# A change to a kernel

A Trainium2 kernel in raw Bass. Each change is traced through the code before it is run; then its result is given, and at the end why.

## The inputs

From the reference program:

~~~python
D_MODEL = 1024
BATCH = 1
SEQ = 1024
DEPTH = 1
DEC_BATCH = 1
DEC_SEQ = 32
PAST_LEN = 128
CHUNK = 64
D_POOL = 512
N_POOL_GROUPS = 4
POOL_GROUP = D_POOL // N_POOL_GROUPS
POOL_WINDOWS = (2, 4, 8, 16)
POOL_HIST = max(POOL_WINDOWS) - 1
D_CONV = 512
CONV_WIDTH = 31
CONV_HIST = CONV_WIDTH - 1
N_EXPERT_GROUPS = 4
EXPERTS_PER_GROUP = 8
TOP_K_INNER = 2
D_EXPERT = 256
IN_COLS = D_POOL + 2 * D_CONV + 2 * D_MODEL
RMS_EPS = 1e-6
LN_EPS = 1e-5
kernel_name = "gated_pool_conformer_hiermoe_stream"
_drawn_inputs = setup_inputs
def setup_inputs(seed: int = 0) -> dict:
    key = jax.random.key(seed)
    ks = jax.random.split(key, 24)
    n = lambda k, s, sc: jax.random.normal(k, s, jnp.float32) * sc
    G, E, F = N_EXPERT_GROUPS, EXPERTS_PER_GROUP, D_EXPERT
    return {
        'x_prompt': n(ks[0], (BATCH, SEQ, D_MODEL), 1.0),
        'x_sample': n(ks[1], (DEC_BATCH, DEC_SEQ, D_MODEL), 1.0),
        'state_pool': n(ks[2], (DEPTH, DEC_BATCH, POOL_HIST, D_POOL), 1.0),
        'state_conv': n(ks[3], (DEPTH, DEC_BATCH, CONV_HIST, D_CONV), 0.5),
        'g_mix': 1.0 + n(ks[4], (DEPTH, D_MODEL), 0.05),
        'w_in': n(ks[5], (DEPTH, D_MODEL, IN_COLS), D_MODEL ** -0.5),
        'w_pool_grp': n(ks[6], (DEPTH, N_POOL_GROUPS, POOL_GROUP, POOL_GROUP), POOL_GROUP ** -0.5),
        'pool_scale': 1.0 + n(ks[7], (DEPTH, D_POOL), 0.1),
        'w_pool_out': n(ks[8], (DEPTH, D_POOL, D_MODEL), D_POOL ** -0.5),
        'w_dw': n(ks[9], (DEPTH, CONV_WIDTH, D_CONV), CONV_WIDTH ** -0.5),
        'b_dw': n(ks[10], (DEPTH, D_CONV), 0.02),
        'ln_g': 1.0 + n(ks[11], (DEPTH, D_CONV), 0.05),
        'ln_b': n(ks[12], (DEPTH, D_CONV), 0.02),
        'w_conv_out': n(ks[13], (DEPTH, D_CONV, D_MODEL), D_CONV ** -0.5),
        'w_out': n(ks[14], (DEPTH, D_MODEL, D_MODEL), D_MODEL ** -0.5),
        'g_ffn': 1.0 + n(ks[15], (DEPTH, D_MODEL), 0.05),
        'w_rg': n(ks[16], (DEPTH, D_MODEL, G), D_MODEL ** -0.5),
        'b_rg': n(ks[17], (DEPTH, G), 0.01),
        'w_re': n(ks[18], (DEPTH, D_MODEL, G * E), D_MODEL ** -0.5),
        'b_re': n(ks[19], (DEPTH, G * E), 0.01),
        'w_gate': n(ks[20], (DEPTH, G, E, D_MODEL, F), D_MODEL ** -0.5),
        'w_up': n(ks[21], (DEPTH, G, E, D_MODEL, F), D_MODEL ** -0.5),
        'w_down': n(ks[22], (DEPTH, G, E, F, D_MODEL), F ** -0.5),
        'g_final': 1.0 + n(ks[23], (D_MODEL,), 0.05),
    }
def setup_inputs(seed=0):
    import zlib
    import numpy as np
    out = dict(_drawn_inputs(seed))
    spreads = {}
    factors = {'ln_b': 4.574, 'b_re': 3.455, 'b_rg': 5.94}
    for name, (base, spread) in spreads.items():
        noise = np.random.default_rng([zlib.crc32(name.encode()), seed]).standard_normal(out[name].shape)
        drawn = base * np.exp(spread * noise) if base else spread * noise
        out[name] = __import__('jax').numpy.asarray(drawn.astype(out[name].dtype))
    for name, factor in factors.items():
        out[name] = (out[name] * factor).astype(out[name].dtype)
    return out
~~~

## The kernel

This version passes the check below. Parts that the changes do not touch are left out, as marked.

~~~python
from contextlib import ExitStack
import concourse.bass as bass
from concourse import mybir
ACT = mybir.ActivationFunctionType
ALU = mybir.AluOpType
AX = mybir.AxisListType
F32 = mybir.dt.float32
F32R = mybir.dt.float32r
BF16 = mybir.dt.bfloat16
U32 = mybir.dt.uint32
I32 = mybir.dt.int32
P = 128
D = 1024
KD = D // P
# ... lines 15 to 17 left out
T = SEQ + DEC
# ... lines 19 to 21 left out
CH = T // 3
CHUNKS = 3
D_POOL = 512
D_CONV = 512
GR = D_POOL // P
PH = 15
CW = 31
HIST = CW - 1
UW = PH + SEQ + PH + DEC
VW = HIST + SEQ + HIST + DEC
CWID = SEQ + HIST + DEC
G = 4
E = 8
GE = G * E
F = 256
KF = F // P
NR = G + GE
CAP = 104
# ... lines 40 to 47 stand in the diff
EARLY = 6
BATCHES = ((0, EARLY), (EARLY, TILES))
WIDE = max(b - a for a, b in BATCHES)
RMS_EPS = 1e-6
LN_EPS = 1e-5
def build(nc, I, O):
    with ExitStack() as ctx:
        def sem(name):
            return ctx.enter_context(nc.semaphore(name))
        cursor = [16512]
        def region(nbytes):
            o = cursor[0]
            cursor[0] += (nbytes + 31) // 32 * 32
            assert cursor[0] <= 229344, cursor
            return o
        def at(name, shape, dt, offset):
            return nc.alloc_sbuf_tensor_at(name, shape, dt, offset=offset)
        def small(name, shape, dt=F32):
# ... lines 66 to 73 left out
        r_yp = region(2 * GR * T * 4)
        r_w = region(6 * KD * P * 4)
        r_s = region(2 * T * 4)
# ... lines 77 to 86 left out
        xs = at("xs", [P, XS, D], F32, r_yp)
        xn = at("xn", [P, XN, D], F32, r_yp + XS * D * 4)
        g_mix_b = at("g_mix_b", [P, D], F32, r_yp + (XS + XN) * D * 4)
        squares = at("squares", [P, D], F32, r_s)
        first_root = at("first_root", [P, 1], F32, r_s + 2 * D * 4)
        r_x = r_m + 30304
        W_AT = [(r_w + s * 4096, r_w + 12288 + s * 4096) for s in range(3)] + [(r_x, r_s + 4096)]
        w_raw = [at(f"w_raw{s}", [P, KD, P], F32, a) for s, (a, b) in enumerate(W_AT)]
        w_lo = [at(f"w_lo{s}", [P, KD, P], F32R, a) for s, (a, b) in enumerate(W_AT)]
        w_hi = [at(f"w_hi{s}", [P, KD, P], F32R, b) for s, (a, b) in enumerate(W_AT)]
# ... lines 97 to 103 left out
        assert 2 * UW * 4 <= 8704 and r_win + 8704 + T * 4 <= r_x
        d_hi = at("d_hi", [P, GR, T], F32R, r_yp)
        d_lo = at("d_lo", [P, GR, T], F32R, r_yp + GR * T * 4)
        y_hi = at("y_hi", [P, GR, T], F32R, r_yp)
        y_lo = at("y_lo", [P, GR, T], F32R, r_yp + GR * T * 4)
# ... lines 109 to 112 left out
        S = at("S", [P, 2, T], F32, r_s)
# ... lines 114 to 116 left out
        ln_pairs = at("ln_pairs", [P, 2, 2, LN_W], F32, r_s)
        ln_total = at("ln_total", [P, 2, LN_W], F32, r_s + 16 * LN_W)
        assert 24 * LN_W <= 2 * T * 4
        xr = at("xr", [P, 2, 512], F32, r_s)
        WO_AT = [[r_yp + q * 2 * T * 4 for q in range(4)], [r_uv + q * 8192 for q in range(4)]]
        wo_raw = [[at(f"wo_raw{h}{q}", [P, 2, 512], F32, o) for q, o in enumerate(WO_AT[h])] for h in range(2)]
        wo_lo = [[at(f"wo_lo{h}{q}", [P, 2, 512], F32R, o) for q, o in enumerate(WO_AT[h])] for h in range(2)]
        wo_hi = [[at(f"wo_hi{h}{q}", [P, 2, 512], F32R, o + 4096) for q, o in enumerate(WO_AT[h])] for h in range(2)]
        Gc = [at(f"Gc{j}", [P, T], F32, r_yp + (2 + j) * T * 4) for j in range(6)] + [S[:, 0, :], S[:, 1, :]]
# ... lines 126 to 136 left out
        h2 = at("h2", [P, 2, D], F32, r_w)
        h2T = at("h2T", [P, 2, KD, P], F32, r_w + 8192)
        g_ffn_b = at("g_ffn_b", [P, D], F32, r_w + 16384)
        w_r = at("w_r", [P, KD, NR], F32, r_w + 20480)
        b_r = at("b_r", [P, NR], F32, r_w + 21632)
        L = at("L", [P, TILES, NR], F32, r_w + 21792)
        squares2 = at("squares2", [P, D], F32, r_s + 4096)
# ... lines 144 to 168 left out
        assert cur[0] <= r_wo + 4096
        N9 = [P, TILES]
        nmax = const("nmax", [P, 1], start=r_s + 8192)
        np_f = const("np_f", [P, 1])
        swap = const("swap", N9)
        assert cur[0] <= r_s + 8448
        tg = const("tg", [P, WIDE, G], start=r_w + 23104)
        gm = const("gm", [P, WIDE])
        best = const("best", [P, TILES, E])
        at_best = const("at_best", [P, TILES, E], U32)
        pair = const("pair", [P, 2, WIDE])
        g_col = const("g_col", [P, KD])
        assert cur[0] <= r_w + 24576
        Ek = const("Ek", [P, 2, TILES, GE], start=r_yp + 28320)
        A = const("A", [P, TILES, GE], BF16)
        tmp = const("tmp", [P, 2, WIDE, GE])
        assert cur[0] <= r_yp + 32768
        slot_f = const("slot_f", [P, CAP], start=r_yp + 32768)
        rank = const("rank", [P, 2, TILES])
        gmax = const("gmax", N9)
        dg = const("dg", [P, TILES, G])
        zsum = const("zsum", N9)
        ex = const("ex", N9)
        den = const("den", N9)
        ge8 = const("ge8", [P, PASSES - 1])
        assert cur[0] <= r_yp + 33792
        slot_rows = const("slot_rows", [P, 2, TILES, 2, GE], BF16, start=r_uv + 32768)
        assert cur[0] <= r_yp
        w_off = [r_yp, r_h, r_h + 24576, r_uv]
        wgu = [at(f"wgu{u}", [P, 2, KD, F], F32, w_off[u]) for u in range(WB)]
# ... lines 199 to 210 stand in the diff
        act_out = at("act_out", [P, F], F32, r_w + 1024)
        AT_hi = at("AT_hi", [P, KF, P], F32R, r_w + 2048)
        AT_lo = at("AT_lo", [P, KF, P], F32R, r_w + 3072)
        end_AT = [at("end_AT_hi", [P, KF, P], F32R, r_h + 57344), at("end_AT_lo", [P, KF, P], F32R, r_h + 58368)]
        wdn_hi = [at("wdn_hi0", [P, D], F32R, r_w + 20480), at("wdn_hi1", [P, D], F32R, r_w + 12288)]
        end_hi = [at(f"end_hi{c}", [P, D], F32R, r_h + 49152 + c * 4096) for c in range(KF)]
        wdn_lo = [at(f"wdn_lo{u}", [P, KF, D], F32R, w_off[u] + 16384) for u in range(WB)]
        FIRST_AT = [r_yp + t * 4096 for t in range(4)] + [r_h + t * 4096 for t in range(4)] + [r_yp + 16384]
        SECOND_AT = [r_uv + t * 4096 for t in range(TILES - 1)] + [r_w + 4096]
        yy = [[at(f"yy{k}{t}", [P, D], F32, (FIRST_AT, SECOND_AT)[k][t]) for t in range(TILES)] for k in range(2)]
        wts = const("wts", [P, TILES, 2], start=r_h + 65536)
        g_idx = const("g_idx", [P, GE])
        wrap = const("wrap", [P, GE])
        found = const("found", [P, GE])
        s_idx = const("s_idx", [P, GE])
        g_now = const("g_now", [P, 4], U32)
        s_now = const("s_now", [P, WB], U32)
        np_i = const("np_i", [P, 2], I32)
        share = const("share", [P, TILES, 2])
        assert cur[0] <= r_m
        g_fin_b = at("g_fin_b", [P, D], F32, r_h + 61440)
        sq3 = at("sq3", [P, 2, D], F32, r_s)
        half_sums = at("half_sums", [P, 2], F32, r_s + 8192)
# ... lines 234 to 237 left out
        ps = ctx.enter_context(nc.psum_tensor("ps", [P, 8, 512], F32))
# ... lines 239 to 269 left out
        s_tail = sem("s_tail")
# ... lines 271 to 324 left out
        s_tx = sem("s_tx")
        s_xtA = sem("s_xtA")
        s_xtD = sem("s_xtD")
# ... lines 328 to 331 left out
        s_dnhi = sem("s_dnhi")
        s_dnlo = sem("s_dnlo")
        s_down = sem("s_down")
        s_yA = sem("s_yA")
        s_yD = sem("s_yD")
# ... lines 337 to 355 left out
        s_ys = [sem(f"s_ys{u}") for u in range(WB)]
# ... lines 357 to 363 left out
        def wait(eng, s, v):
            if not isinstance(v, int) or v > 0:
                eng.wait_ge(s, v)
# ... lines 367 to 388 left out
        def first(it):
            return isinstance(it, int) and it == 0
        def last(i, u):
            return isinstance(i, int) and i == GE // WB - 1 and u == WB - 1
        def ending(i, u):
            return isinstance(i, int) and i == GE // WB - 1 and u >= WB - 2
# ... lines 395 to 418 left out
        AT_PANEL = {p: m for m, p in enumerate(PANELS)}
# ... lines 420 to 428 left out
        EV_A = {p: i + 1 for i, p in enumerate(ev_A)}
        EV_D = {p: i + 1 for i, p in enumerate(ev_D)}
# ... lines 431 to 452 left out
        LAST_CO = NPAN - 1
        w_po_v = I["w_pool_out"][0].rearrange("(k p) m -> p k m", p=P)
        w_co_v = I["w_conv_out"][0].rearrange("(k p) m -> p k m", p=P)
        w_out_v = I["w_out"][0].rearrange("(k p) m -> p k m", p=P)
        M_TILES = [(0, 2), (2, 5), (5, TILES - 1)]
        def by_tile(j, a, b):
            return M[:, j, a * P:b * P].rearrange("p (t c) -> p t c", c=P)
        def m_ready(t):
            return KD - 1 + next(c + 1 for c in range(CHUNKS) if t < M_TILES[c][1] or c == CHUNKS - 1)
        TAIL = [8, 1, 3, 5, 0, 2, 4, 6, 7]
        SECOND_ORDER = [8, 1, 3, 0, 5, 2, 4, 6, 7]
        LN_PIECES = [(a, min(LN_W, CWID - a)) for a in range(0, CWID, LN_W)]
        END = TAIL[-1]
        ADDED = [t for t in TAIL[:-1] if t not in SUMMED]
        FIRST_ADDS = ADDED + [END]
        LEFT, RIGHT = slice(0, 512), slice(512, 1024)
        def total(t, n):
            return ps[:, t:t + 2, :].rearrange("p h d -> p (h d)") if t in SUMMED else x1[0:n, t, :]
# ... lines 471 to 477 stand in the diff
        RANK_BANK = (7, 3)
        FIND_BANK, FIND_AGAIN = 2, 4
        @block.sync
        def _(sp):
            def panel_load(m):
                s, K = slot_of(m), depth(m)
                if m > FIRST:
                    sp.wait_ge(s_mm, mm_count(slot_before(m), 2))
                sp.dma_start(w_raw[s][:, 0:K], panel_source(m)).then_inc(s_w[s], 16)
            def wo_load(h, q):
                sp.dma_start(wo_raw[h][q][:], w_out_v[:, 2 * q:2 * q + 2, h * 512:(h + 1) * 512]).then_inc(s_wo[h][q], 16)
            def residual_load(n):
                h, t = divmod(n, TILES)
                src, rows = x_rows(t)
                sp.dma_start(xr[0:rows, n % 2, :], src[:, h * 512:(h + 1) * 512]).then_inc(s_xr[n % 2], 16)
            for t in range(TILES):
                src, n = x_rows(t)
                if t >= XS:
# ... lines 496 to 501 left out
                if t == 5:
                    for q, v in enumerate(("b_dw", "ln_g", "ln_b", "pool_scale")):
# ... lines 504 to 548 left out
            def load(e, it, u, which, wait_used=True):
                parts = ((gate_v, wgu[u][:, 0], s_gp, PAIRS), (up_v, wgu[u][:, 1], s_gp, PAIRS), (down_v, wdn[u][:], s_down, 1))
                for n, (src, dst, s_used, each) in enumerate(parts):
                    if n not in which:
                        continue
                    if wait_used:
                        wait(sp, s_used, (it - WB + 1) * each)
                    s1 = src[e] if isinstance(e, int) else src[bass.ds(e, 1)].rearrange("a p k f -> (a p) k f")
# ... lines 557 to 559 left out
            for n in range(2 * TILES):
# ... lines 561 to 564 left out
                if h == 1 and t >= 2:
                    h2_store(t - 2)
                    for u, part in EARLY_LOADS[t]:
                        sp.wait_ge(s_o, TILES + 3 * u)
                        load(u * E, 0, u, (part,), False)
            h2_store(TILES - 2)
            load(2 * E, 0, 2, (2,), False)
            h2_store(TILES - 1)
            sp.wait_ge(s_o, 2 * TILES)
            load((WB - 1) * E, 0, WB - 1, (0, 1, 2), False)
            sp.wait_ge(s_sC, 2)
            for q, of in enumerate(("prompt", "sample")):
                sp.dma_start(O["new_conv_" + of][0, 0], ends_out[0:HIST, q, :]).then_inc(s_tail, 16)
                sp.dma_start(O["new_pool_" + of][0, 0], ends_out[HIST:HIST + PH, q, :]).then_inc(s_tail, 16)
            sp.wait_ge(s_xg[0], 16)
            for u in range(WB):
                load(u * E + 1, WB + u, u, (0, 1))
                if u > 0:
                    load((u - 1) * E + 1, WB + u - 1, u - 1, (2,))
            with sp.Fori(2, GE // WB) as i:
                for u in range(WB):
                    it = i * WB + u
                    load(u * E + i, it, u, (0, 1))
                    if u > 0:
                        load((u - 1) * E + i, it - 1, u - 1, (2,))
                    else:
                        load((WB - 1) * E + i - 1, it - 1, WB - 1, (2,))
# ... lines 592 to 595 left out
            with sp.If(n_pass > 1):
                with sp.Fori(1, n_pass) as p:
                    with sp.Fori(0, GE // WB) as i:
                        for u in range(WB):
                            load(u * E + i, p * GE + i * WB + u, u, (0, 1, 2))
# ... lines 601 to 603 left out
            for u in range(WB):
                sp.wait_ge(s_ys[u], more * (16 * (GE // WB)) + 16 * (GE // WB - 1))
            for t in range(4):
                rows_back(0, t, s_yf)
            sp.wait_ge(s_tx, n_pass * (2 * GE))
# ... lines 609 to 611 left out
            for u in range(WB):
                sp.wait_ge(s_ys[u], n_pass * (16 * (GE // WB)))
            for t in SECOND_ORDER:
                rows_back(1, t, s_yy[t])
            for i, t in enumerate(TAIL[:-1]):
                store(i, t)
            for h, cols in enumerate((LEFT, RIGHT)):
# ... lines 619 to 621 left out
            sp.wait_ge(s_tail, 64)
        @block.gpsimd
        def _(pool):
# ... lines 625 to 670 left out
            def x1_times_g(t, h):
                n = P if t < TILES - 1 else LAST
                pool.wait_ge(s_res, h * TILES + t + 1)
                cols = slice(h * 512, (h + 1) * 512)
# ... lines 675 to 706 left out
            def scatter(p, i, u):
                it = p * GE + i * WB + u
                pool.wait_ge(s_yA, it + 1)
                pool.wait_ge(s_yD, it + 1)
                pool.reg_add(s_bound, pool.zero_reg, 2 * T - 1)
                pool.indirect_dma_start(out=YK, out_offset=bass.IndirectOffsetOnAxis(ap=s_now[0:CAP, u:u + 1], axis=0),
                                        in_=Y[u][0:CAP, :], in_offset=None,
                                        bounds_check=s_bound, oob_is_err=False).then_inc(s_ys[u], 16)
# ... lines 715 to 733 left out
        def _(act):
            def h_hi_copy(t):
                n = P if t < TILES - 1 else LAST
                act.wait_ge(s_xT, t + 1)
                for q in range(2):
                    a = act.activation(h_hi[:, 4 * q:4 * q + 4, t * P:t * P + n], turned(t, q, n), ACT.Copy)
                a.then_inc(s_hhi, 1)
            def split_hi(m):
                s, K = slot_of(m), depth(m)
                act.wait_ge(s_w[s], 16 * load_count(m))
                act.activation(w_hi[s][:, 0:K], w_raw[s][:, 0:K], ACT.Copy).then_inc(s_whi, 1)
# ... lines 745 to 751 left out
            for t in range(TILES):
# ... lines 753 to 760 left out
                if t == 6:
                    act.wait_ge(s_ident, 2)
                    grow(V, 0, 0, 0, HIST, ACT.Copy)
                if t == 8:
                    grow(U, GR - 1, 2, 0, PH, ACT.Copy)
                    grow(V, 0, 0, 1, HIST, ACT.Copy)
# ... lines 767 to 777 left out
            act.activation(grp_hi[:], grp_raw[:], ACT.Copy).then_inc(s_grphi, 1)
            grow(U, GR - 1, 2, 1, PH, ACT.Copy)
            grow(V, 0, 0, 2, HIST, ACT.Sigmoid)
            grow(U, GR - 1, 2, 2, PH, ACT.Copy)
            def diff_hi(n):
                g = GR - 1 - n
                act.wait_ge(s_diff, n + 1)
                act.activation(d_hi[:, g, :], diff[:], ACT.Copy).then_inc(s_dhi, 1)
            def group_hi(i):
                g, c = GRP[i]
                act.wait_ge(s_grp, i + 1)
                act.activation(y_hi[:, g, c * CH:(c + 1) * CH], ps[:, 6 + i % 2, 0:CH], ACT.Copy,
# ... lines 790 to 793 left out
            def evict(m, c):
# ... lines 795 to 797 left out
                elif kind == "u":
                    grow(U, j, m, c, PH, ACT.Copy)
# ... lines 800 to 807 left out
            def ln_square(p):
                a, w = LN_PIECES[p]
                act.wait_ge(s_cen, p + 1)
                wait(act, s_qsum, p)
                act.activation(ln_sq[:, :, 0:w], C[:, :, a:a + w], ACT.Square).then_inc(s_csq, 1)
            def ln_root(p):
                w = LN_PIECES[p][1]
                act.wait_ge(s_var, p + 1)
                wait(act, s_norm, p)
# ... lines 817 to 826 left out
            def m_hi(j):
                act.wait_ge(s_madd, 3 * (j + 1))
                act.activation(m_parts[:, 0, j], by_tile(j, 0, TILES - 1), ACT.Copy)
                act.activation(m_parts_end[:, 0, j], M[:, j, FULL:T], ACT.Copy).then_inc(s_mhi, 1)
            def wo_split_hi(h, q):
                act.wait_ge(s_wo[h][q], 16)
                act.activation(wo_hi[h][q][:], wo_raw[h][q][:], ACT.Copy).then_inc(s_wohi, 1)
# ... lines 834 to 882 left out
            for c in range(CHUNKS):
                act.wait_ge(s_madd, 3 * (KD - 1) + c + 1)
                a, b = M_TILES[c]
                op = act.activation(m_parts[:, 0, KD - 1, a:b], by_tile(KD - 1, a, b), ACT.Copy)
                if c == CHUNKS - 1:
                    op = act.activation(m_parts_end[:, 0, KD - 1], M[:, KD - 1, FULL:T], ACT.Copy)
# ... lines 889 to 891 left out
            def h2_turned(t):
                n = P if t < TILES - 1 else LAST
                act.wait_ge(s_h2T, t + 1)
                wait(act, s_lg, t - 1)
                for q in range(2):
                    src = ps[:, 4 + q, :].rearrange("p (k t) -> p k t", k=4)[:, :, 0:n]
                    a = act.activation(h2T[:, t % 2, 4 * q:4 * q + 4, 0:n], src, ACT.Copy)
                a.then_inc(s_h2c, 1)
            def h2_scaled(t):
# ... lines 901 to 903 left out
                act.activation(h2[0:n, t % 2, :], h2[0:n, t % 2, :], ACT.Copy, scale=rstd[0:n, t:t + 1]).then_inc(s_h2e, 1)
            def rows_low(q):
                lo, hi = BATCHES[q]
                for k in range(2):
                    act.wait_ge(s_ek, 2 * q + k + 1)
                    act.activation(slot_rows[:, k, lo:hi, 1], Ek[:, k, lo:hi], ACT.Copy, scale=row_lo[:]).then_inc(s_lo, 1)
            for t in range(TILES):
# ... lines 911 to 914 left out
                wait(act, s_sq2, t)
# ... lines 916 to 924 left out
            def gate_hi(it, u, loads, j):
                act.wait_ge(s_wl[u], 32 * loads)
                wait(act, s_gp, (it - 1) * PAIRS + j + 1)
                act.activation(wgu_hi[j][:], wgu[u][:, :, PIECES[j], :], ACT.Copy).then_inc(s_gh, 1)
            act.wait_ge(s_h2st[1], 16 * (TILES // 2))
            act.wait_ge(s_lg, TILES)
            for j in range(PAIRS):
                act.wait_ge(s_wl[0], 32)
                act.activation(wgu_hi[j][:], wgu[0][:, :, PIECES[j], :], ACT.Copy).then_inc(s_gh, 1)
            rows_low(1)
            act.wait_ge(s_sT, 1)
            for q in range(2):
                op = act.activation(ends_out[:, q, :], ps[0:HIST + PH, 4 + 2 * q, :], ACT.Copy)
            op.then_inc(s_sC, 1)
            def exponentials():
                act.wait_ge(s_ra, 1)
                act.activation(dg[:], dg[:], ACT.Exp).then_inc(s_re, 1)
                act.wait_ge(s_ra, 2)
# ... lines 943 to 957 stand in the diff
                act.wait_ge(s_tact, it + 1)
                if out is AT_hi:
# ... lines 960 to 976 stand in the diff
                if last(i, u):
                    act.wait_ge(s_tx, 2 * it + 2)
                    down_hi(p, i, u, end_hi)
                act.wait_ge(s_gp, (it + 1) * PAIRS)
                wait(act, s_prod, it)
                act.activation(sg[0:CAP, :], ps[0:CAP, 2 + b, 0:F], ACT.Silu).then_inc(s_sg, 1)
                if not last(i, u):
                    x_turned(it + 1)
                    for j in range(AHEAD, PAIRS):
                        gate_hi(it + 1, (u + 1) % WB, p * (GE // WB) + i + (u + 1) // WB + 1, j)
                if last(i, u):
# ... lines 988 to 1000 stand in the diff
            def one(p):
                if not isinstance(p, int):
                    for j in range(PAIRS):
                        gate_hi(p * GE, 0, p * (GE // WB) + 1, j)
                x_turned(p * GE)
                if isinstance(p, int):
                    exponentials()
# ... lines 1008 to 1014 stand in the diff
                    for q, t in enumerate(SUMMED):
                        act.activation(w_diag[:, q, k, :], ident[:], ACT.Copy, scale=wts[:, t, k:k + 1]).then_inc(s_wd, 1)
                act.activation(end_diag[:], ident[:], ACT.Copy, scale=wts[:, END, 1:2]).then_inc(s_wd, 1)
                act.activation(sumsq[:, 0:1], eps_rms[:], ACT.Sqrt)
                for i, t in enumerate(TAIL[:-1]):
                    n = P if t < TILES - 1 else LAST
                    if t in SUMMED:
                        act.wait_ge(s_ps, SUMMED.index(t) + 1)
                    else:
                        act.wait_ge(s_fa, ADDED.index(t) + 1)
                    wait(act, s_fq, i - 1)
                    act.activation(sq3[0:n, i % 2, :], total(t, n), ACT.Square, accum_out=sumsq[0:n, t:t + 1]).then_inc(s_fq, 1)
                    act.wait_ge(s_fq, i + 1)
                    act.activation(rstd[0:n, t:t + 1], sumsq[0:n, t:t + 1], ACT.Sqrt, scale=1.0 / D,
                                   bias=eps_rms[0:n, :]).then_inc(s_fs, 1)
                act.wait_ge(s_fa, len(ADDED) + 1)
                act.activation(sq3[:, 0, LEFT], x1[:, END, LEFT], ACT.Square, accum_out=half_sums[:, 0:1]).then_inc(s_fq, 1)
                act.wait_ge(s_ps, len(SUMMED) + 1)
# ... lines 1033 to 1037 left out
        def _(dve):
# ... lines 1039 to 1178 left out
            halves = [0]
            def ln_add(src, q, w, s_done):
                dve.tensor_tensor(ln_pairs[:, q, :, 0:w], src[:, 0:2], src[:, 2:4], ALU.add).then_inc(s_half, 1)
                halves[0] += 1
                dve.wait_ge(s_half, halves[0])
                dve.tensor_tensor(ln_total[:, q, 0:w], ln_pairs[:, q, 0, 0:w], ln_pairs[:, q, 1, 0:w], ALU.add).then_inc(s_done, 1)
            def ln_mean_sum(p):
# ... lines 1186 to 1189 left out
                wait(dve, s_mean, p)
                ln_add(C[:, :, a:a + w], 0, w, s_csum)
            def ln_square_sum(p):
                w = LN_PIECES[p][1]
                dve.wait_ge(s_csq, p + 1)
                wait(dve, s_var, p)
# ... lines 1196 to 1311 left out
            def h2_tile(t):
                dve.wait_ge(s_rs2, t + 1)
                wait(dve, s_h2st[t % 2], 16 * (t // 2))
# ... lines 1315 to 1332 left out
            def choose(q):
# ... lines 1334 to 1346 left out
                chain(dve.scalar_tensor_tensor(out=only.rearrange("p t (g e) -> p t g e", g=G),
                                               in0=tgb.unsqueeze(3).to_broadcast((P, nb, G, E)), scalar=-1.0e30, in1=le,
# ... lines 1349 to 1422 left out
                dve.tensor_tensor(ex[:], best[:, :, 1], best[:, :, 0], ALU.subtract).then_inc(s_ra, 1)
                dve.wait_ge(s_cnt, 1)
                chain(dve.tensor_reduce(nmax[:], ps[:, 5, 0:GE], AX.X, ALU.max))
                chain(dve.tensor_tensor(ge8[:], nmax[:].to_broadcast((P, PASSES - 1)), thr[:], ALU.is_gt))
                chain(dve.tensor_reduce(np_f[:], ge8[:], AX.X, ALU.add))
                dve.tensor_scalar(np_i[:, 1:2], np_f[:], 0.0, None, ALU.add)
                dve.tensor_scalar(np_i[:, 0:1], np_f[:], 1.0, None, ALU.add).then_inc(s_np, 1)
                dve.wait_ge(s_re, 2)
                chain(dve.tensor_reduce(zsum[:], dg[:], AX.X, ALU.add))
                chain(dve.tensor_scalar(den[:], ex[:], 1.0, None, ALU.add))
                chain(dve.tensor_tensor(den[:], den[:], zsum[:], ALU.mult))
                dve.scalar_tensor_tensor(out=share[:, :, 0], in0=swap[:], scalar=0.5, in1=ex[:], op0=ALU.is_lt, op1=ALU.max)
                dve.tensor_tensor(share[:, :, 1], swap[:], ex[:], ALU.max)
                chain(dve.reciprocal(den[:], den[:]))
                chain(dve.tensor_tensor(wts[:], share[:], den[:].unsqueeze(2).to_broadcast((P, TILES, 2)), ALU.mult))
            def gate_lo(it, u, j):
                dve.wait_ge(s_gh, it * PAIRS + j + 1)
                dve.tensor_tensor(wgu_lo[u][:, :, PIECES[j], :], wgu[u][:, :, PIECES[j], :], wgu_hi[j][:].bitcast(F32),
# ... lines 1441 to 1452 stand in the diff
                return ap[0:rows, e:e + 1] if isinstance(e, int) else ap[0:rows, bass.ds(e, 1)]
# ... lines 1454 to 1473 stand in the diff
                it = p * GE + i * WB + u
                b = u % 2
                if not (isinstance(i, int) and i == GE // WB - 1):
                    g_column(u * E + i + 1, u)
                if last(i, u):
                    down_lo(it, u, end_hi)
                dve.wait_ge(s_sg, it + 1)
                wait(dve, s_tact, it)
                dve.tensor_tensor(act_out[0:CAP, :], sg[0:CAP, :], ps[0:CAP, 2 + b, F:2 * F], ALU.mult).then_inc(s_prod, 1)
                nu = (u + 1) % WB
                if not last(i, u):
                    x_turned(it + 1)
                    for j in range(AHEAD, PAIRS):
                        gate_lo(it + 1, nu, j)
                if last(i, u):
                    dve.wait_ge(s_tx, 2 * it)
# ... lines 1490 to 1499 stand in the diff
                    for j in range(AHEAD):
                        gate_lo(it + 2, (u + 2) % WB, j)
            def one(p):
                step_no = [0]
                def prep(op):
                    step_no[0] += 1
                    op.then_inc(s_prep, 1)
                    dve.wait_ge(s_prep, p * PREP + step_no[0])
                if not isinstance(p, int):
                    for k in range(2):
                        placed(k, 0, TILES).then_inc(s_where, 1)
                dve.wait_ge(s_rows, p + 1)
                if isinstance(p, int):
                    dve.wait_ge(s_ct, 2)
                slots = ps[0:CAP, FIND_BANK if isinstance(p, int) else FIND_AGAIN, 0:4 * GE]
                parts = slots.rearrange("p (h e) -> p e h", h=4)
                by_group = parts.rearrange("p (g e) h -> p g e h", g=G)
                offset = 0.0 if isinstance(p, int) else TOP
                if isinstance(p, int):
                    with nc.allow_low_precision(reason="row numbers are whole numbers below 4096"):
                        dve.tensor_reduce(g_now[0:CAP, 0:WB], by_group[:, :, 0, :], AX.X, ALU.add).then_inc(s_gc, WB)
                prep(dve.tensor_reduce(found[0:CAP], parts, AX.X, ALU.add))
                prep(dve.tensor_scalar(wrap[0:CAP], found[0:CAP], TOP - offset, pad_add[0:CAP, :], ALU.is_ge, ALU.mult))
                prep(dve.scalar_tensor_tensor(out=g_idx[0:CAP], in0=found[0:CAP], scalar=offset, in1=wrap[0:CAP],
                                              op0=ALU.add, op1=ALU.add))
                if not isinstance(p, int):
                    dve.tensor_copy(g_now[0:CAP, 0:WB], g_idx[0:CAP].rearrange("p (g e) -> p g e", g=G)[:, :, 0]).then_inc(s_gc, WB)
                prep(dve.tensor_scalar(s_idx[0:CAP], found[0:CAP], 2.0, 2.0 * offset, ALU.mult, ALU.add))
                prep(dve.tensor_reduce(wrap[0:CAP], slots[:, 2 * GE:4 * GE].rearrange("p (h e) -> p e h", h=2), AX.X, ALU.add))
                prep(dve.scalar_tensor_tensor(out=s_idx[0:CAP], in0=wrap[0:CAP], scalar=0.0, in1=s_idx[0:CAP],
                                              op0=ALU.is_lt, op1=ALU.add))
                prep(dve.tensor_scalar(rank[:], rank[:], -float(CAP), None, ALU.add))
                if isinstance(p, int):
                    dve.wait_ge(s_cnt, 1)
                for j in range(PAIRS):
                    gate_lo(p * GE, 0, j)
                x_turned(p * GE)
                if isinstance(p, int):
                    passes_and_weights()
# ... lines 1539 to 1545 stand in the diff
            def add_expert(t, k, cols, s_done):
                n = rows_of(t)
                dve.scalar_tensor_tensor(out=x1[0:n, t, cols], in0=yy[k][t][0:n, cols], scalar=wts[0:n, t, k:k + 1],
                                         in1=x1[0:n, t, cols], op0=ALU.mult, op1=ALU.add).then_inc(s_done, 1)
            def add_first(t):
                dve.wait_ge(s_yf, 16 * TILES)
                add_expert(t, 0, slice(0, D), s_f1)
            def add_second(t):
                dve.wait_ge(s_yy[t], 16)
                dve.wait_ge(s_f1, FIRST_ADDS.index(t) + 1)
                add_expert(t, 1, LEFT if t == END else slice(0, D), s_fa)
            def finish(t):
                i, n = TAIL.index(t), rows_of(t)
                dve.wait_ge(s_fs, i + 1)
                dve.reciprocal(rstd[0:n, t:t + 1], rstd[0:n, t:t + 1]).then_inc(s_fr, 1)
                dve.wait_ge(s_fr, i + 1)
                dve.scalar_tensor_tensor(out=x1[0:n, t, :], in0=total(t, n), scalar=rstd[0:n, t:t + 1],
                                         in1=g_fin_b[0:n, :], op0=ALU.mult, op1=ALU.mult).then_inc(s_fo, 1)
# ... lines 1564 to 1590 left out
        def _(pe):
            def product(m, c, hi, lo):
                s, K = slot_of(m), depth(m)
                for k in range(K):
                    for q, (a, r) in enumerate(((w_hi, hi), (w_hi, lo), (w_lo, hi))):
# ... lines 1596 to 1644 left out
            def grouped(i):
# ... lines 1646 to 1653 left out
                for q, (a, r) in enumerate(((grp_hi, d_hi), (grp_hi, d_lo), (grp_lo, d_hi))):
                    op = pe.matmul(ps[:, 6 + i % 2, 0:CH], a[:, g, :], r[:, g, c * CH:(c + 1) * CH], start=(q == 0), stop=(q == 2))
                op.then_inc(s_grp, 1)
            def mean(p):
                w = LN_PIECES[p][1]
                pe.wait_ge(s_csum, p + 1)
                wait(pe, s_cen, p)
                pe.matmul(ps[:, 6, 0:w], ln_mean[:], ln_total[:, 0, 0:w], start=True, stop=True).then_inc(s_mean, 1)
            def variance(p):
                w = LN_PIECES[p][1]
                pe.wait_ge(s_qsum, p + 1)
                wait(pe, s_lstd, p)
# ... lines 1666 to 1689 left out
            def h2_turn(t):
                n = P if t < TILES - 1 else LAST
                pe.wait_ge(s_res, TILES + t + 1)
                wait(pe, s_h2c, t)
# ... lines 1694 to 1697 left out
            def logits(t):
# ... lines 1699 to 1702 left out
                wait(pe, s_lrow, t)
# ... lines 1704 to 1735 left out
            def out_part(n, ks):
                h, t = divmod(n, TILES)
                for k in ks:
# ... lines 1739 to 1746 left out
                    else:
                        o = 2 * KD * FULL + k * 2 * LAST
                        both = hT[:, o:o + P]
                        terms = ((both, wo_hi), (both, wo_lo))
                    for q, (a, w) in enumerate(terms):
# ... lines 1752 to 1778 left out
            logits(TILES - 2)
            h2_turn(TILES - 1)
            ranks_before()
            logits(TILES - 1)
            find(0)
            pe.wait_ge(s_lrow, TILES)
            pe.wait_ge(s_sC, 1)
            for q in range(2):
                for g in range(GR):
                    m = pe.transpose(ps[0:HIST + PH, 4 + 2 * q, g * P:(g + 1) * P], ends[:, q, g, :], ident[:])
            m.then_inc(s_sT, 1)
            keep_running(0, 1)
            ranks(1)
            keep_running(0, 3)
            find(1).then_inc(s_rows, 1)
            for t in range(TILES):
                m = pe.matmul(ps[:, 5, 0:GE], one_b[:], A[:, t, :], start=(t == 0), stop=(t == TILES - 1))
            m.then_inc(s_cnt, 1)
# ... lines 1797 to 1803 stand in the diff
                    m = pe.transpose(ps[:, c // 4, (c % 4) * P:(c % 4) * P + r], X[0:r, u, c * P:(c + 1) * P], ident[0:r, 0:r])
                    if c % 4 == 3:
                        m.then_inc(s_tx, 1)
            def act_turn(it, u):
                pe.wait_ge(s_prod, it + 1)
                turned_in = act_out[0:CAP, :].rearrange("r (p c) -> r c p", c=KF)
                for c in range(KF):
                    m = pe.transpose(ps[:, 2 + u % 2, c * P:c * P + CAP], turned_in[:, c, :], ident[0:CAP, 0:CAP])
                m.then_inc(s_tact, 1)
            def down(it, u, halves, turned, columns=(0, 1)):
                A_hi, A_lo = turned
                b = u % 2
                pe.wait_ge(s_act, it + 1)
                wait(pe, s_yA, it - 1)
                wait(pe, s_yD, it - 1)
                pe.wait_ge(s_dnlo, it + 1)
                for h in columns:
                    cols = slice(h * 512, (h + 1) * 512)
                    for c in range(KF):
                        for q, (a, w) in enumerate(((A_hi, halves[c][:, cols]), (A_lo, halves[c][:, cols]),
                                                    (A_hi, wdn_lo[u][:, c, cols]))):
                            m = pe.matmul(ps[0:CAP, 4 + 2 * b + h, :], a[:, c, 0:CAP], w, start=(c + q == 0),
                                          stop=(c == KF - 1 and q == 2))
                if columns[-1] == 1:
                    m.then_inc(s_down, 1)
            def step(p, i, u):
                it = p * GE + i * WB + u
                b = u % 2
# ... lines 1832 to 1851 stand in the diff
                if last(i, u):
                    down(it - 1, u - 1, wdn_hi, (AT_hi, AT_lo), (0,))
                    act_turn(it, u)
                    down(it - 1, u - 1, wdn_hi, (AT_hi, AT_lo), (1,))
                else:
                    if not (isinstance(i, int) and i == 0 and u == 0):
                        down(it - 1, (u - 1) % WB, wdn_hi, (AT_hi, AT_lo))
                    act_turn(it, u)
            def one(p):
                if isinstance(p, int):
                    keep_running(0, 14)
                else:
                    wait(pe, s_yA, p * GE)
                    for k in range(2):
                        pe.wait_ge(s_where, 2 * p + 2 + k + 1)
                        for t in range(TILES):
                            m = pe.matmul(ps[0:CAP, FIND_AGAIN, 2 * k * GE:2 * (k + 1) * GE], where[:, k, t, :],
                                          slot_rows[:, k, t].rearrange("p h e -> p (h e)"),
# ... lines 1870 to 1873 left out
                n = pass_count(pe) if isinstance(p, int) else None
# ... lines 1875 to 1890 left out
            def tail(passes):
                residual(0)
                residual(2)
                pe.wait_ge(s_yA, passes * GE)
                pe.wait_ge(s_yD, passes * GE)
# ... lines 1896 to 1929 left out
~~~

## The check

Each version is built for the chip and then run in the instruction-level simulator with its race detector on. The run must end, and the outputs must be finite and agree with the reference within bounds. A version can fail by a data race, a semaphore race, a deadlock, NaN or inf, wrong values, a read of memory that it has not written, or a refusal by the build. The simulator fills memory that was never written with NaN and refuses most reads of bytes that still belong to an earlier tile.

## Change 1, to the kernel above

~~~diff
--- before.py
+++ after.py
@@ -40,8 +40,7 @@
 PASSES = (T + CAP - 1) // CAP
 TOP = 2048.0
 WB = 4
-WHOLE = 1
-PIECES = [slice(c, min(c + 2, KD)) for c in range(WHOLE, KD, 2)]
+PIECES = [slice(c, c + 2) for c in range(0, KD, 2)]
 PAIRS = len(PIECES)
 AHEAD = 2
 SUMMED = (0, 2, 4, 6)
@@ -199,12 +198,10 @@
         wdn = [at(f"wdn{u}", [P, KF, D], F32, w_off[u] + 16384) for u in range(WB)]
         X = at("X", [P, 4, D], F32, r_h + 49152)
         Y = [at(f"Y{u}", [P, D], F32, o) for u, o in enumerate((r_uv + 24576, r_uv + 28672, r_s + 4352, r_wo))]
-        XT = at("XT", [P, WHOLE, P], F32, r_yp + 24576)
-        XT_hi = at("XT_hi", [P, KD - WHOLE, P], F32R, r_yp + 24576 + WHOLE * P * 4)
-        XT_lo = at("XT_lo", [P, KD - WHOLE, P], F32R, r_yp + 24576 + KD * P * 4)
-        assert 24576 + (2 * KD - WHOLE) * P * 4 <= 32768
+        XT_hi = at("XT_hi", [P, KD, P], F32R, r_yp + 24576)
+        XT_lo = at("XT_lo", [P, KD, P], F32R, r_yp + 28672)
         wgu_lo = [at(f"wgu_lo{u}", [P, 2, KD, F], F32R, w_off[u]) for u in range(WB)]
-        wgu_hi = [at(f"wgu_hi{j}", [P, 2, 2, F], F32R, (r_w + 4096, r_w + 8192, r_s, r_w + 16384)[j])[:, :, 0:PIECES[j].stop - PIECES[j].start]
+        wgu_hi = [at(f"wgu_hi{j}", [P, 2, 2, F], F32R, (r_w + 4096, r_w + 8192, r_s, r_w + 16384)[j])
                   for j in range(PAIRS)]
         where = at("where", [P, 2, TILES, CAP], BF16, r_yp + 24576)
         sg = at("sg", [P, F], F32, r_w)
@@ -471,7 +468,7 @@
         def act_turned(u):
             return ps[:, 2 + u % 2, 0:KF * P].rearrange("p (c t) -> p c t", c=KF)[:, :, 0:CAP]
         def split_chunks(rows=P):
-            return ps[:, 0:2, :].rearrange("p b (c t) -> p (b c) t", c=4)[:, WHOLE:KD, 0:CAP]
+            return ps[:, 0:2, :].rearrange("p b (c t) -> p (b c) t", c=4)[:, :, 0:CAP]
         BIAS, LN_G, LN_B, SCALE = 0, GR, 2 * GR, 3 * GR
         AT_TAPS, AT_CONV, AT_VECS = PH, PH + CW, PH + CW + HIST
         PREP = 7
@@ -943,15 +940,12 @@
                 act.activation(ex[:], ex[:], ACT.Exp).then_inc(s_re, 1)
                 act.activation(sumsq[:, 0:1], eps_rms[:], ACT.Silu)
             def x_turned(it):
-                act.wait_ge(s_tx, 2 * it + 1)
+                if first(it):
+                    for n, part in enumerate((slice(0, 4), slice(4, KD))):
+                        act.wait_ge(s_tx, n + 1)
+                        act.activation(XT_hi[:, part, 0:CAP], split_chunks()[:, part], ACT.Copy).then_inc(s_xtA, 1)
+                    return
                 wait(act, s_gp, it * PAIRS)
-                act.activation(XT[:, :, 0:CAP], ps[:, 0, :].rearrange("p (c t) -> p c t", c=4)[:, 0:WHOLE, 0:CAP],
-                               ACT.Copy).then_inc(s_xtA, 1)
-                if first(it):
-                    act.activation(XT_hi[:, 0:4 - WHOLE, 0:CAP], split_chunks()[:, 0:4 - WHOLE], ACT.Copy).then_inc(s_xtA, 1)
-                    act.wait_ge(s_tx, 2 * it + 2)
-                    act.activation(XT_hi[:, 4 - WHOLE:, 0:CAP], split_chunks()[:, 4 - WHOLE:], ACT.Copy).then_inc(s_xtA, 1)
-                    return
                 act.wait_ge(s_tx, 2 * it + 2)
                 act.activation(XT_hi[:, :, 0:CAP], split_chunks(), ACT.Copy).then_inc(s_xtA, 1)
             def at_hi(u, it, out):
@@ -960,17 +954,20 @@
                     wait(act, s_down, it)
                 act.activation(out[:, :, 0:CAP], act_turned(u), ACT.Copy).then_inc(s_athi, 1)
             n_pass = []
-            def y_out(it, u, uses):
+            def y_out(it, u, uses, shared):
                 act.wait_ge(s_down, it + 1)
                 wait(act, s_ys[u], 16 * uses)
                 if isinstance(it, int) and it == 0:
                     act.wait_ge(s_tail, 64)
-                act.activation(Y[u][0:CAP, 0:512], ps[0:CAP, 4 + 2 * (u % 2), :], ACT.Copy).then_inc(s_yA, 1)
+                b = 4 + 2 * (u % 2)
+                if shared:
+                    act.activation(Y[u][0:CAP, 0:512], ps[0:CAP, b, :], ACT.Copy).then_inc(s_yA, 1)
+                else:
+                    act.activation(Y[u][0:CAP, :].rearrange("p (h d) -> p h d", h=2), ps[0:CAP, b:b + 2, :], ACT.Copy).then_inc(s_yA, 1)
             def down_hi(p, i, u, halves):
                 act.wait_ge(s_wn[u], 16 * (p * (GE // WB) + i + 1))
                 for c in range(KF):
-                    op = act.activation(halves[c][:], wdn[u][:, c, :], ACT.Copy)
-                op.then_inc(s_dnhi, 1)
+                    act.activation(halves[c][:], wdn[u][:, c, :], ACT.Copy).then_inc(s_dnhi, 1)
             def step(p, i, u):
                 it = p * GE + i * WB + u
                 b = u % 2
@@ -988,13 +985,14 @@
                     at_hi(u, it, end_AT[0])
                 if last(i, u) and isinstance(p, int):
                     n_pass.append(pass_count(act))
-                if not (isinstance(i, int) and i == 0 and u == 0):
-                    y_out(it - 1, (u - 1) % WB, p * (GE // WB) + i + (u - 1) // WB)
-                if not last(i, u):
+                if last(i, u):
+                    y_out(it - 1, (u - 1) % WB, p * (GE // WB) + i + (u - 1) // WB, True)
+                else:
                     at_hi(u, it, AT_hi)
-                if not last(i, u):
                     wait(act, s_down, it)
                     down_hi(p, i, u, wdn_hi)
+                    if not (isinstance(i, int) and i == 0 and u == 0):
+                        y_out(it - 1, (u - 1) % WB, p * (GE // WB) + i + (u - 1) // WB, False)
                 if not ending(i, u):
                     for j in range(AHEAD):
                         gate_hi(it + 2, (u + 2) % WB, p * (GE // WB) + i + (u + 2) // WB + 1, j)
@@ -1008,7 +1006,7 @@
                 for j in range(AHEAD):
                     gate_hi(p * GE + 1, 1, p * (GE // WB) + 1, j)
                 groups(act, step, p)
-                y_out(p * GE + GE - 1, WB - 1, (p + 1) * (GE // WB) - 1)
+                y_out(p * GE + GE - 1, WB - 1, (p + 1) * (GE // WB) - 1, True)
                 return n_pass[0]
             def tail(passes):
                 for k in range(2):
@@ -1441,12 +1439,12 @@
                                   ALU.subtract).then_inc(s_gl, 1)
             def x_turned(it):
                 if first(it):
-                    for n, part in enumerate((slice(0, 4 - WHOLE), slice(4 - WHOLE, KD - WHOLE))):
-                        dve.wait_ge(s_xtA, n + 2)
+                    for n, part in enumerate((slice(0, 4), slice(4, KD))):
+                        dve.wait_ge(s_xtA, n + 1)
                         dve.tensor_tensor(XT_lo[:, part, 0:CAP], split_chunks()[:, part], XT_hi[:, part, 0:CAP].bitcast(F32),
                                           ALU.subtract).then_inc(s_xtD, 1)
                     return
-                dve.wait_ge(s_xtA, 2 * it + 3)
+                dve.wait_ge(s_xtA, it + 2)
                 wait(dve, s_gp, it * PAIRS)
                 dve.tensor_tensor(XT_lo[:, :, 0:CAP], split_chunks(), XT_hi[:, :, 0:CAP].bitcast(F32), ALU.subtract).then_inc(s_xtD, 1)
             def column(ap, e, rows=CAP):
@@ -1454,20 +1452,21 @@
             def g_column(e, u):
                 dve.tensor_copy(g_now[:, u:u + 1], column(g_idx, e, P)).then_inc(s_gc, 1)
             n_pass = []
-            def y_out(it, u, uses, e):
+            def y_out(it, u, uses, e, shared):
+                wait(dve, s_ys[u], 16 * uses)
+                if not shared:
+                    dve.tensor_copy(s_now[0:CAP, u:u + 1], column(s_idx, e)).then_inc(s_yD, 1)
+                    return
+                dve.tensor_copy(s_now[0:CAP, u:u + 1], column(s_idx, e))
                 dve.wait_ge(s_down, it + 1)
-                wait(dve, s_ys[u], 16 * uses)
-                if isinstance(it, int) and it == 0:
-                    dve.wait_ge(s_tail, 64)
-                dve.tensor_copy(s_now[0:CAP, u:u + 1], column(s_idx, e))
                 dve.tensor_copy(Y[u][0:CAP, 512:1024], ps[0:CAP, 5 + 2 * (u % 2), :]).then_inc(s_yD, 1)
             def at_lo(u, it, parts):
                 dve.wait_ge(s_athi, it + 1)
                 dve.tensor_tensor(parts[1][:, :, 0:CAP], act_turned(u), parts[0][:, :, 0:CAP].bitcast(F32),
                                   ALU.subtract).then_inc(s_act, 1)
             def down_lo(it, u, halves):
-                dve.wait_ge(s_dnhi, it + 1)
                 for c in range(KF):
+                    dve.wait_ge(s_dnhi, it * KF + c + 1)
                     op = dve.tensor_tensor(wdn_lo[u][:, c, :], wdn[u][:, c, :], halves[c][:].bitcast(F32), ALU.subtract)
                 op.then_inc(s_dnlo, 1)
             def step(p, i, u):
@@ -1490,10 +1489,11 @@
                     at_lo(u, it, end_AT)
                 if last(i, u) and isinstance(p, int):
                     n_pass.append(pass_count(dve))
-                if not (isinstance(i, int) and i == 0 and u == 0):
-                    y_out(it - 1, (u - 1) % WB, p * (GE // WB) + i + (u - 1) // WB, (u - 1) * E + i if u > 0 else (WB - 1) * E + i - 1)
                 if not last(i, u):
                     at_lo(u, it, (AT_hi, AT_lo))
+                if not (isinstance(i, int) and i == 0 and u == 0):
+                    y_out(it - 1, (u - 1) % WB, p * (GE // WB) + i + (u - 1) // WB, (u - 1) * E + i if u > 0 else (WB - 1) * E + i - 1,
+                          last(i, u))
                 if not last(i, u):
                     down_lo(it, u, wdn_hi)
                 if not ending(i, u):
@@ -1539,7 +1539,7 @@
                 for j in range(AHEAD):
                     gate_lo(p * GE + 1, 1, j)
                 groups(dve, step, p)
-                y_out(p * GE + GE - 1, WB - 1, (p + 1) * (GE // WB) - 1, GE - 1)
+                y_out(p * GE + GE - 1, WB - 1, (p + 1) * (GE // WB) - 1, GE - 1, True)
                 return n_pass[0]
             def rows_of(t):
                 return P if t < TILES - 1 else LAST
@@ -1797,7 +1797,7 @@
             def x_turn(it, u, quarter):
                 pe.wait_ge(s_xg[u], 16 * (quarter + 1))
                 if not first(it):
-                    pe.wait_ge(s_xtA, 2 * it + 1)
+                    pe.wait_ge(s_xtA, it + 1)
                     pe.wait_ge(s_xtD, it + 1)
                 for c in range(KD):
                     r = P if c == 0 else CAP
@@ -1832,20 +1832,18 @@
                 both = ps[0:CAP, 2 + b, :].rearrange("p (h f) -> p h f", h=2)
                 if isinstance(i, int) and i == 0 and u == 0:
                     pe.wait_ge(s_prep, (p + 1) * PREP)
-                pe.wait_ge(s_xtA, 1 if first(it) else 2 * it + 2)
+                pe.wait_ge(s_xtA, 1 if first(it) else it + 2)
                 wait(pe, s_act, it - 1)
                 pe.wait_ge(s_wl[u], 32 * (p * (GE // WB) + i + 1))
-                for c in range(WHOLE):
-                    pe.matmul(both, XT[:, c, 0:CAP], wgu[u][:, :, c, :], start=(c == 0), stop=False)
                 pe.wait_ge(s_xtD, 1 if first(it) else it + 2)
                 for j in range(PAIRS):
-                    if first(it) and j == 1:
+                    if first(it) and j == PAIRS // 2:
                         pe.wait_ge(s_xtD, 2)
                     pe.wait_ge(s_gl, it * PAIRS + j + 1)
                     for k, c in enumerate(range(PIECES[j].start, PIECES[j].stop)):
                         for q, (a, w) in enumerate(((XT_hi, wgu_hi[j][:, :, k, :]), (XT_lo, wgu_hi[j][:, :, k, :]),
                                                     (XT_hi, wgu_lo[u][:, :, c, :]))):
-                            m = pe.matmul(both, a[:, c - WHOLE, 0:CAP], w, start=(c + q == 0), stop=(c == KD - 1 and q == 2))
+                            m = pe.matmul(both, a[:, c, 0:CAP], w, start=(c + q == 0), stop=(c == KD - 1 and q == 2))
                     m.then_inc(s_gp, 1)
                 if not last(i, u):
                     x_turn(it + 1, (u + 1) % WB, p * (GE // WB) + i + (u + 1) // WB)
~~~

### Trace

1. The hunks, in diff order:
 - `PIECES` becomes four pairs 0-2, 2-4, 4-6, 6-8, and `WHOLE` goes.
 - `XT` goes. `XT_hi` and `XT_lo` each hold 8 chunks. `wgu_hi[j]` loses its slice.
 - `split_chunks` covers all 8 chunks of banks 0-1.
 - ACT `x_turned` increments `s_xtA` twice on the first trip and once afterwards.
 - ACT `y_out` takes `shared`. Unshared, it copies two banks into all of Y[u].
 - `down_hi` increments `s_dnhi` per half.
 - ACT `step` puts `y_out` after `at_hi` and `down_hi`, except at the last.
 - DVE `x_turned` gets new counts. Its unshared `y_out` only writes `s_now` and drops the `s_down` wait. `at_lo` comes before `y_out`, and `down_lo` waits per half.
 - PE `x_turn` and `step` get new `s_xtA` counts, and the fp32 chunk 0 matmul goes.

2. Pieces and space. `range(0, 8, 2)` gives 4 pieces, so `PAIRS` stays 4, and every count of the form `it * PAIRS` keeps its scale.
 XT_hi takes 8*128*4 = 4096 bytes, r_yp+24576 to 28672. XT_lo runs from 28672 to 32768, where `slot_f` starts.
 XT and XT_hi together occupied the same first range, and XT_lo ended at 32256. The new bytes are 32256 to 32768. `tmp` lies there: Ek takes 2304 bytes from 28320 to 30624, A 576 to 31200, tmp 1536 to 32736. Is tmp still live? It belongs to the selection that makes Ek and A. DVE writes XT_lo in `one(0)` only after `dve.wait_ge(s_rows, p + 1)` and `dve.wait_ge(s_cnt, 1)`, both downstream of that selection.

3. wgu_hi[3] is now written in full, r_w+16384 to 20480. Its neighbours are wdn_hi1, ending at 16384, and wdn_hi0, starting at 20480, so it fits exactly. The bytes were `g_ffn_b`: DVE's reads of it precede the last logits, and ACT's `h2_scaled(TILES - 1)`, ahead of the gate copies, comes after the pool's reads. ACT waits `s_lg, TILES` before the first gate copy.

4. s_xtA by hand. Trip 0 leaves 2, trip 1 leaves 3, trip it leaves it+2.
 - DVE `x_turned(it)` waits it+2: this trip's copy.
 - PE `step` waits it+2 and `x_turn(it)` waits it+1, which is trip it-1. At it=1 that is 2, both first-trip copies; at it=31 it is 32.
 - s_xtD is also 2 and then 1 each, so it+1 and it+2 remain right.
 On trip 0 PE starts at s_xtA 1 and s_xtD 1, uses chunks 0-3 in j=0,1, then waits s_xtD 2 at j = 4//2 = 2, where chunk 4 begins. The halves match.

5. Banks 0 and 1. On trip 0 ACT reads bank 0 after s_tx 1 while PE fills bank 1. DVE reads bank 0 after s_xtA 1 while ACT reads bank 1. On later trips ACT waits `2 * it + 2`, so both banks are filled, and DVE follows ACT. PE overwrites them only after both counts. No bank is shared at one time.

6. XT_hi reuse: `wait(act, s_gp, it * PAIRS)` remains before the write, and covers PE's reads of trip it-1. XT_lo has the same wait on DVE.

7. The accumulation in bank 2+b: `start=(c + q == 0)` now fires at j=0, k=0, q=0, the first matmul issued there. `stop` falls at c=7, q=2. Operand `a[:, c, 0:CAP]` has 8 chunks. Chunk 0 now uses the three fp32r products that the other seven already used, so no new size of error arises.

8. Does `down_lo` count correctly? ACT increments s_dnhi KF=2 times per trip. DVE waits 2*it+1 and then 2*it+2. At c=0 DVE overwrites `wdn[u][:, 0]` in place while ACT may still read `wdn[u][:, 1]`: different bytes. At it=31 the waits are 63 and 64, also matching.

9. Unshared `y_out` on ACT. Source `ps[0:CAP, b:b + 2, :]` is 1024 fp32 over two banks; the Trainium skill states that trn2 may read several PSUM banks in one instruction. The destination view is [CAP, 2, 512], so shapes agree. Could PE overwrite a bank meanwhile? For it-1 the banks are 4+2b and 5+2b; `down(it)` uses the other pair, and `down(it + 1)` waits `s_yA` at it, meaning y_out(it-1) is complete. The s_yD count no longer proves a bank read, but DVE reads none there. At the last trip both counts again cover their halves, and the tail waits both.

10. Who orders Y's second half, now ACT's write? ACT waits `s_ys[u]` at 16*uses itself, so the earlier scatter has drained. The `s_tail` wait for Y[0] stays on ACT. Y[2], r_s+4352 to 8448, covers nmax, np_f and swap at 8192, which DVE reads in `passes_and_weights`. ACT reaches y_out(2) in step 3, after s_prod and s_athi work that DVE does later than those reads. Scatter waits both s_yA and s_yD, hence all of Y and s_now.

11. DVE without `s_down`: `at_lo` now precedes y_out and overwrites AT_lo, which down(it-1) reads. Is that a race? ACT's `at_hi` waits `s_down` at it when `out is AT_hi`, before incrementing s_athi, and `at_lo` waits s_athi at it+1. The order passes through ACT. end_AT has separate bytes. s_now is guarded by s_ys against the earlier scatter. It sits beside s_idx and g_idx, which DVE writes without s_tail, so dropping that wait exposes only a small allocation of the same kind.

12. Deadlock through the later y_out? In trip it PE does gate matmuls, x_turn(it+1), down(it-1), act_turn(it).
 - down(it-1) needs s_yA it-2: ACT step it-2 ended with y_out(it-3), giving it-2. Enough.
 - at_hi(it) needs act_turn(it), which needs s_prod, issued earlier in DVE's step.
 - down_hi needs s_down it and the weight load, neither of which depends on y_out(it-1).
 - gate_hi(it+2) needs PE pieces j=0,1 of trip it+1, which need s_act it and x_turned(it+1), already issued.
 The pool's step order is left out. Even in the old order y_out(it-1) needed down(it-1), issued after x_turn(it+1), so a scatter ahead of gather it+1 would already have blocked; the new order adds only act_turn(it), which follows without another gather.
 At the last trip, PE does down(30) left, act_turn(31), down(30) right; ACT does at_hi(31), then y_out(30); DVE does at_lo(31), then y_out(30). No cycle.

13. Later passes: s_xtA, s_dnhi and s_yD continue linearly in it. `where` covers the same XT_hi bytes as before, and DVE's final shared y_out waits s_down for trip 31 before rewriting it. Bank 4 is reused only after PE's s_yA wait at p*GE.

14. Nothing followed ends in a failure. The riskiest access is at_lo's write of AT_lo without a direct s_down wait, closed by `wait(act, s_down, it)` before s_athi. Next is ACT's two-bank read, closed by PE's `wait(pe, s_yA, it - 1)`. The forecast is a pass, with some doubt left for the pool step and other unprinted lines.

Verdict before the run: it passes the check (chance of passing: 86 in 100).

### Result

The version passed the check. It also gave the right result on a Trainium2 chip.

## Why change 1 passed

A near version failed with a data race:

~~~text
PsumBankConflict: PSUM bank conflict (core 0): DVE READ(ps) and the earlier Activation READ(ps) both use PSUM bank 0, partitions 0-31, and nothing orders them: the earlier instruction is Activation instruction #281 and engine DVE is only synchronized with Activation instructions through #280.
Prior Instruction I-1626 : ACT Activation wait:S[s_tx]>=1 out=[dt.float32r@XT_hi_186_set+256:[[1024, 128], [128, 2], [1, 104]]] in=[dt.float32@ps_set+256:[[4096, 128], [128, 2], [1, 104]], 0, 1, 0] func=ActivationFunctionType.Copy  update:S[s_xtA]++1
[cut]
~~~

From that version to this one (the hunks that bear on the fault; 2 others are left out):

~~~diff
--- before.py
+++ after.py
@@ -942,6 +942,6 @@
             def x_turned(it):
                 if first(it):
-                    for n, part in enumerate(PIECES):
-                        act.wait_ge(s_tx, n // 2 + 1)
+                    for n, part in enumerate((slice(0, 4), slice(4, KD))):
+                        act.wait_ge(s_tx, n + 1)
                         act.activation(XT_hi[:, part, 0:CAP], split_chunks()[:, part], ACT.Copy).then_inc(s_xtA, 1)
                     return
@@ -1440,10 +1440,10 @@
             def x_turned(it):
                 if first(it):
-                    for n, part in enumerate(PIECES):
+                    for n, part in enumerate((slice(0, 4), slice(4, KD))):
                         dve.wait_ge(s_xtA, n + 1)
                         dve.tensor_tensor(XT_lo[:, part, 0:CAP], split_chunks()[:, part], XT_hi[:, part, 0:CAP].bitcast(F32),
                                           ALU.subtract).then_inc(s_xtD, 1)
                     return
-                dve.wait_ge(s_xtA, PAIRS + it)
+                dve.wait_ge(s_xtA, it + 2)
                 wait(dve, s_gp, it * PAIRS)
                 dve.tensor_tensor(XT_lo[:, :, 0:CAP], split_chunks(), XT_hi[:, :, 0:CAP].bitcast(F32), ALU.subtract).then_inc(s_xtD, 1)
~~~

The easiest place to break is the first-trip handoff of transposed X between ACT and DVE. After `act.wait_ge(s_tx, n + 1)`, ACT copies one part of `split_chunks()`, and DVE subtracts that part after `dve.wait_ge(s_xtA, n + 1)`. So DVE reads part 0 while ACT may be reading part 1.

`c=4` in `split_chunks` puts chunks 0-3 in bank 0 and 4-7 in bank 1. `enumerate((slice(0, 4), slice(4, KD)))` therefore gives each part its own bank.

The near version used `enumerate(PIECES)`, parts of two chunks. Its message shows ACT reading `ps_set+256` into `XT_hi_186_set+256`, two chunks of 104 columns: chunks 2-3, still bank 0. DVE is synchronized only through #280, likely the copy of chunks 0-1, so its named read is likely the subtract of chunks 0-1. The columns are disjoint, but the bank and partitions 0-31 are shared.

The rule is in both the message and the Trainium skill's PSUM page: two engines may not use one bank and quadrant at once, two reads included. On later trips DVE waits `it + 2`, after ACT's whole copy. The near version on a chip: not run.

The trace in hindsight. The forecast was right. Step 5 decided it: ACT and DVE hold different banks on trip 0, and step 4's counts (2, then it+2) recount correctly. One slip is in step 12: "ACT step it-2 ended with y_out(it-3)". When not `ending`, two `gate_hi` calls follow that `y_out`; the count it-2 stands. The same step says that the new order "adds only act_turn(it)", but `down_hi`, with its wait on `s_wn[u]`, now also precedes the unshared `y_out`; the step's earlier point that this load does not depend on y_out(it-1) still closes it. Step 10 counts `s_athi` as DVE work, but ACT increments it in `at_hi`; `s_prod`, which `act_turn` waits for, carries that order.

Step 14 ranked `at_lo` and the two-bank read as riskiest, not the step 5 handoff where the near version failed. Step 11 closed the dropped `s_tail` wait loosely: the deciding line is ACT's own `act.wait_ge(s_tail, 64)`, since ACT now writes all of Y[0] on that trip. Step 12's pool order rested on left-out lines; the result settles it for this run. Step 13's later passes depend on `n_pass`, whose value in this run is not printed.

To carry over. When a PSUM handoff between ScalarE and VectorE is cut by columns into parts that overlap in time, check that each cut falls on a 2 KiB bank boundary: disjoint columns of one bank and quadrant still collide, even when both engines only read.
